# A change to a kernel

A Trainium2 kernel in Tile. Each change is traced through the code before it is run; then its result is given, and at the end why.

## The inputs

From the reference program:

~~~python
D_MODEL = 1024
BATCH = 1
SEQ = 512
DEPTH = 1
CHUNK = 64
D_MIX = D_MODEL
D_MLSTM = D_MIX // 2
N_MLSTM_HEADS = 4
DH_MLSTM = D_MLSTM // N_MLSTM_HEADS
CONV_W = 4
D_GMLP = D_MIX - D_MLSTM
N_GMLP_GROUPS = 8
DG_GMLP = D_GMLP // N_GMLP_GROUPS
GMLP_BLOCK = 128
D_IN = 4 * D_MLSTM + 2 * N_MLSTM_HEADS + 2 * D_GMLP
N_EXPERT_GROUPS = 4
EXPERTS_PER_GROUP = 8
N_EXPERTS = N_EXPERT_GROUPS * EXPERTS_PER_GROUP
TOP_K = 2
D_FF_EXPERT = 512
MOE_BLOCK = 128
EPS = 1e-6
DEPTH_2 = 2
N_MIXERS = 2
N_HGRN_LAYERS = (DEPTH_2 + 1) // 2
N_ATTN_LAYERS = DEPTH_2 // 2
HGRN_EXPAND = 128
HGRN_HEADS = D_MODEL // HGRN_EXPAND
HGRN_KEY_DIM = HGRN_EXPAND
HGRN_VAL_DIM = D_MODEL // HGRN_HEADS
HGRN_QK_WIDTH = HGRN_HEADS * HGRN_KEY_DIM
HGRN_V_WIDTH = HGRN_HEADS * HGRN_VAL_DIM
HGRN_IN_WIDTH = 2 * HGRN_QK_WIDTH + 2 * HGRN_V_WIDTH
HGRN_CHUNK = 64
ATTN_HEAD_DIM = 128
DILATED_GROUPS = ((128, 1), (512, 4), (2048, 16))
HEADS_PER_GROUP = 4
N_GROUPS = len(DILATED_GROUPS)
def setup_inputs(seed=0):
    out = dict(first_inputs(seed))
    for name, value in second_inputs(seed + 1).items():
        if name != "x":
            out[name + "_2"] = value
    return out
def setup_inputs(seed=0):
    import zlib
    import numpy as np
    out = dict(_drawn_inputs(seed))
    spreads = {}
    factors = {'b_igate': 64.0,
     'g_gmlp_v': 128.384,
     'b_spatial': 200.0,
     'b_router_group': 3.001,
     'b_router_expert': 3.042,
     'norm_mix_2': 3.174,
     'norm_ffn_2': 3.084,
     'hgrn_lb_logits_2': 2.816,
     'hgrn_out_norm_2': 4.092,
     'final_norm_2': 7.119}
    for name, (base, spread) in spreads.items():
        noise = np.random.default_rng([zlib.crc32(name.encode()), seed]).standard_normal(out[name].shape)
        drawn = base * np.exp(spread * noise) if base else spread * noise
        out[name] = __import__('jax').numpy.asarray(drawn.astype(out[name].dtype))
    for name, factor in factors.items():
        out[name] = (out[name] * factor).astype(out[name].dtype)
    return out
~~~

## The kernel

This version passes the check below. Parts that the changes do not touch are left out, as marked.

~~~python
from contextlib import ExitStack
import math
import numpy as np
import concourse.bass as bass
import concourse.tile as tile
from concourse import mybir
import concourse._compat as _compat
def _warn_once_fixed(msg, *args, **kwargs):
    pass
_compat.warn_once_per_call_stack = _warn_once_fixed
_compat.log.warn_once_per_call_stack = _warn_once_fixed
FT = mybir.dt.float32
# ... lines 13 to 24 left out
class Kern:
    def __init__(s, tc, a):
        s.tc, s.nc, s.a = tc, tc.nc, a
        s.slot = 0
# ... lines 29 to 51 left out
    def evac_split(s, H, L, src, g=None, eng=None, then=None):
        eng = eng or s.nc.vector
        if g is None:
            return s.nc.scalar.copy(H, src), eng.tensor_sub(L, src, H.bitcast(FT))
# ... lines 56 to 64 left out
    def wload(s, src, parts=None, w=None):
# ... lines 66 to 70 left out
        if tag is None:
            w = []
            for i, nm in enumerate(("wH", "wL")):
                t = s.whl.tile([128, 1024], FR, name=nm)
                t = t.bitcast(FT)
                w.append(t)
# ... lines 77 to 81 left out
        if parts is not None:
            for i in range(2):
                parts[i].append((to[i], src[:, i * 1024:(i + 1) * 1024]))
# ... lines 85 to 114 left out
    def transpose_rows(s, h, i, x, halves=(0, 4)):
        nc = s.nc
        for k in halves:
            ps = s.ps.tile([128, 4, 128], FT, name="aux")
            for kk in range(4):
                nc.tensor.transpose(ps[:, kk, :], h[:, i, (k + kk) * 128:(k + kk + 1) * 128], s.ident)
# ... lines 121 to 165 left out
    def spread(s, rc, pool, then=None):
        ps = s.ps.tile([128, 4, 128], FT, name="aux")
        for i in range(4):
            t = s.nc.tensor.transpose(ps[:, i], rc[:, i:i + 1].to_broadcast([128, 128]), s.ident)
# ... lines 170 to 172 left out
        s.nc.scalar.copy(rb, ps.rearrange("p a b -> p (a b)"))
# ... lines 174 to 187 left out
    def dense(s, units, act, token_major, ks=None, blocks=False, g=None, order=None, pre=None):
        nc = s.nc
        out = []
        for _ in range(4):
            o = s.pm.tile([128, 512], FT, name="mm")
            out.append(o)
# ... lines 194 to 203 left out
        for k, j in order or [(k, j) for k in range(n) for j in range(4)]:
# ... lines 205 to 215 left out
            for p, (l, r) in enumerate(ops):
                s.mms.append(nc.tensor.matmul(out[j], l, r, start=(seen[j] == 0 and p == 0),
# ... lines 218 to 227 left out
    def out_rows(s, h, w, act, k0=0, rc=None):
# ... lines 229 to 231 left out
        for i in range(4):
            js = slice(i * 128, (i + 1) * 128)
            for n in range(2):
                o = s.pm.tile([128, 512], FT, name="mm")
# ... lines 236 to 241 left out
    def out_tiles(s, h, ws, act, rc=None):
        W = [[s.wsplit(w, u) for u in range(2)] for w in ws]
        aH, aL = act
        for i in range(4):
            js = slice(i * 128, (i + 1) * 128)
            for n in range(2):
                o = s.pm.tile([128, 512], FT, name="mm")
# ... lines 249 to 265 left out
def mixer(s, h, later):
# ... lines 267 to 271 left out
    for i in range(4):
        nc.sync.dma_start(h[:, i], a["x"][i * 128:(i + 1) * 128])
        if i in (0, 3):
            Wv.append(s.wload(a["w_in"][len(Wv)]))
# ... lines 276 to 324 left out
    gp = s.pm.tile([128, 512], FT, name="mm")
# ... lines 326 to 350 left out
    for J in range(4):
# ... lines 352 to 360 left out
        nc.tensor.transpose(pc[:, J, :], cb, s.ident[0:4, 0:4])
        nc.tensor.transpose(pc[:, 4 + J, :], M[:, 128 * J:128 * J + 128], s.ident[0:4, 0:4])
        rowA.append(rs)
# ... lines 364 to 368 left out
    for hd in range(4):
        PT = []
        for J in range(4):
# ... lines 372 to 380 left out
            pt = s.wk.tile([128, n], FT, name=f"pt{J}")
            v.scalar_tensor_tensor(pt, S[:, :n], 128.0 ** -0.5, E[:, :n], op0=OP.mult, op1=OP.mult)
            PT.append(pt)
# ... lines 384 to 394 left out
    for i in range(4):
        nc.scalar.activation(vg[:, i], o[i], AF.Gelu_apprx_tanh, scale=rc[:, i:i + 1])
        sq = s.wk.tile([128, 512], FT, name="t2")
        nc.scalar.activation(sq, vg[:, i], AF.Square, accum_out=vss[:, i:i + 1])
    vr = s.rsqrt(vss, 1.0 / 512, 4)
    for i in range(4):
        v.scalar_tensor_tensor(vg[:, i], vg[:, i], vr[:, i:i + 1], gv, op0=OP.mult, op1=OP.mult)
    u = cst.tile([128, 4, 512], FT, name="u")
    o = s.dense(unit_list([s.wload(a["w_in"][10 + i]) for i in range(2)]), x, True, g=g1)
    for i in range(4):
        nc.scalar.activation(u[:, i], o[i], AF.Gelu_apprx_tanh, scale=rc[:, i:i + 1])
    aq = cst.tile([128, 4, 4], FT, name="aq")
    v.tensor_scalar(aq, nq, -1.0, None, op0=OP.mult)
    v.tensor_tensor(aq, aq, nq, op=OP.max)
    v.tensor_tensor(aq, aq, eM, op=OP.max)
    v.reciprocal(aq, aq)
    zss = cst.tile([128, 4, 4], FT, name="zss")
    zz = so
    for i in range(4):
        sq = s.wk.tile([128, 512], FT, name="t2")
        nc.scalar.activation(sq, zz[:, i], AF.Square)
        v.tensor_reduce(zss[:, i], sq.rearrange("p (g c) -> p g c", g=4), axis=AX.X, op=OP.add)
    v.tensor_mul(zss, zss, aq)
    v.tensor_mul(zss, zss, aq)
    zr = s.rsqrt(zss.rearrange("p a b -> p (a b)"), 1.0 / 128, 16)
    v.tensor_mul(zr, zr, aq.rearrange("p a b -> p (a b)"))
    for i in range(4):
        v.tensor_mul(z[:, i], z[:, i], zr[:, 4 * i:4 * i + 4, None].to_broadcast([128, 4, 128]))
    for g in range(8):
        gs = slice(g * 64, (g + 1) * 64)
        mx = s.ps.tile([128, 4, 64], FT, name="aux")
        nc.tensor.matmul(mx, wsp[:, g], vg[:, :, gs], start=True, stop=True)
        v.scalar_tensor_tensor(u[:, :, gs], mx, bs[:, g:g + 1], u[:, :, gs], op0=OP.add, op1=OP.mult)
    gss = cst.tile([128, 4, 8], FT, name="gss")
    for i in range(4):
        sq = s.wk.tile([128, 512], FT, name="t2")
        nc.scalar.activation(sq, u[:, i], AF.Square)
        v.tensor_reduce(gss[:, i], sq.rearrange("p (g c) -> p g c", g=8), axis=AX.X, op=OP.add)
    gr = s.rsqrt(gss.rearrange("p a b -> p (a b)"), 1.0 / 64, 32)
    for i in range(4):
        v.tensor_mul(u[:, i].rearrange("p (g c) -> p g c", g=8), u[:, i].rearrange("p (g c) -> p g c", g=8),
                     gr[:, 8 * i:8 * i + 8, None].to_broadcast([128, 8, 64]))
    def y_T(src, k0):
        for e in range(4):
            ps = s.ps.tile([128, 512], FT, name="aux")
            for i in range(4):
                nc.tensor.transpose(ps[:, i * 128:(i + 1) * 128], src[:, i, e * 128:(e + 1) * 128], s.ident)
            s.evac_split(yT[0][:, k0 + e], yT[1][:, k0 + e], ps, gy[:, k0 + e:k0 + e + 1])
    def out_part(k0):
        for n in range(2):
            s.out_half(h, n, s.wload(a["w_out"][(k0 // 4) * 2 + n]), yT, [k0, k0 + 1, k0 + 2, k0 + 3], tiles=(k0 == 4 and n == 1))
    yT = s.split_x()
    y_T(zz, 0)
    out_part(0)
    y_T(u, 4)
    out_part(4)
def pack_mixer(I):
    c = np.ascontiguousarray
    w = I["w_in"][0]
    def half(cols):
        return c(w[:, cols].reshape(2, 4, 128, 512).transpose(0, 2, 1, 3).reshape(2, 128, 2048))
    order = [slice(1024, 1536), slice(0, 512), slice(512, 1024), slice(1536, 2048), slice(2568, 3080), slice(2056, 2568)]
    d = {}
    d["w_in"] = np.concatenate([half(o) for o in order])
    wif = np.zeros((128, 8, 128), np.float32)
    wif[:, :, 0:4] = w[:, 2048:2052].reshape(8, 128, 4).transpose(1, 0, 2)
    wif[:, :, 32:36] = w[:, 2052:2056].reshape(8, 128, 4).transpose(1, 0, 2)
    d["w_if"] = wif
    d["b_if"] = c(np.stack([I["b_igate"][0], I["b_fgate"][0]], 1))
    d["conv"] = c(I["conv_qk"][0].reshape(4, 8, 128).transpose(2, 1, 0))
    d["g_y"] = c(np.concatenate([I["g_mlstm_out"][0], I["g_gmlp_out"][0]]).reshape(8, 128).T)
    d["g_gmlp_v"] = I["g_gmlp_v"][0]
    d["norm1_g"] = c(I["norm1_g"][0].reshape(8, 128).T)
    d["b_sp"] = c(I["b_spatial"][0].T)
    d["w_sp"] = c(I["w_spatial"][0].transpose(2, 0, 1))
    wo = I["w_out"][0].reshape(2, 4, 128, 2, 512).transpose(0, 3, 2, 1, 4)
    d["w_out"] = c(wo.reshape(4, 128, 2048))
    e = np.zeros((36, 4, 128), np.float32)
    for i in range(4):
        e[i, i] = e[32 + i, i] = 1
# ... lines 475 to 481 stand in the diff
    wr = rt.tile([128, 8, 36], FT, name="wr")
    nc.scalar.dma_start(wr, a["w_rt"])
    brt = rt.tile([128, 36], FT, name="brt")
    nc.scalar.dma_start(brt, bass.AP(tensor=a["b_rt"].tensor, offset=a["b_rt"].offset, ap=[[0, 128], [1, 36]]))
    tab = rt.tile([128, 3, 128], FT, name="tab")
    nc.scalar.dma_start(tab, a["moe_tab"])
    io = rt.tile([128, 512], FT, name="io")
    nc.scalar.dma_start(io, a["iota512"])
    order = rt.tile([128, 2, 128], BF, name="order")
    starts = rt.tile([128, 32], BF, name="starts")
    nc.gpsimd.memset(order[:, 1], 1.0)
    nc.gpsimd.tensor_copy(order[:, 0], tab[:, 2])
    nc.gpsimd.tensor_scalar(starts, tab[:, 0, 0:32], 1.0 / 128, None, op0=OP.mult)
    for k in range(8):
        v.tensor_scalar(wr[:, k], wr[:, k], g2[:, k:k + 1], None, op0=OP.mult)
    nc.gpsimd.memset(s.sd, 0.0)
    nc.gpsimd.tensor_copy(s.sd[:, :, 1], tab[:, 1, 0:4])
    nc.gpsimd.tensor_scalar(s.sd[:, :, 5], tab[:, 1, 0:4], -1024.0, None, op0=OP.add)
    return g2, wr, brt, tab, io, order, starts
def moe(s, h, tables, early):
    nc, a, tc = s.nc, s.a, s.tc
    v = nc.vector
    mo, wk, late, sd = s.mo, s.wk, s.late, s.sd
    g2, wr, brt, tab, io, order, starts = tables
    row = tab[:, 0]
    eid, movable, twice = row[:, 32:64], tab[:, 1, 32:64], tab[:, 1, 64:96]
    strict, ones = order[:, 0], order[:, 1]
    def T(name, *shape, p=128, dt=FT):
        t = mo.tile([p, *shape], dt, name=name)
        return t
    def features(other):
        return (late if other else s.rt).tile([128, 8, 128], FT, name="xg", bufs=1)
    first = [s.pm.tile([128, 4, 128], FT, name="gu", bufs=2) for _ in range(2)]
    rc = s.small.tile([128, 4], FT, name="rc", bufs=2)
    def columns(i):
        xt = features(i == 3)
        if i == 3:
            s.row_scales(h, rc, i)
        pt = []
        for k in (0, 4):
            ps = s.ps.tile([128, 4, 128], FT, name="aux")
            for kk in range(4):
                pt.append(nc.tensor.transpose(ps[:, kk, :], h[:, i, (k + kk) * 128:(k + kk + 1) * 128], s.ident))
            if k and i == 3:
                v.tensor_copy(xt[:, 4:8], ps)
            else:
                nc.scalar.copy(xt[:, k:k + 4], ps)
# ... lines 529 to 535 stand in the diff
    def in_order(*groups):
        for g, n in zip(groups, groups[1:]):
            for m in n:
                s.after(m, g[-1])
    lg, pen, l1 = T("lg", 4, 36), T("pen", 4, 4), T("l1", 4, 32)
    A = T("A", 4, 32, dt=BF)
    E = T("E", 2, 4, 32)
    gm, m1, m2, sm = T("gm", 4), T("m1", 4), T("m2", 4), T("sm", 3, 4)
    gl = lg[:, :, 0:4]
    def choose(i, pl):
        c = slice(i, i + 1)
        def maximum(x, powers, m, e, f):
            v.tensor_reduce(m[:, c], x, axis=AX.X, op=OP.max)
            v.scalar_tensor_tensor(e, x, m[:, c], powers, op0=OP.is_equal, op1=OP.mult, accum_out=sm[:, f, c])
        def first(out, e, f, op):
            v.tensor_scalar(out, e, 2.0, sm[:, f, c], op0=OP.mult, op1=op)
        l, p = l1[:, i], pen[:, i]
        v.scalar_tensor_tensor(lg[:, i], pl, rc[:, c], brt, op0=OP.mult, op1=OP.add)
        maximum(gl[:, i], row[:, 96:100], gm, p, 0)
        first(p, p, 0, OP.is_le)
        v.scalar_tensor_tensor(l.rearrange("p (g e) -> p g e", g=4), p[:, :, None].to_broadcast([128, 4, 8]), -1e30,
                               lg[:, i, 4:36].rearrange("p (g e) -> p g e", g=4), op0=OP.mult, op1=OP.add)
        for r, m in enumerate((m1, m2)):
            e = E[:, r, i]
            maximum(l, row[:, 64:96], m, e, 1 + r)
            first(e, e, 1 + r, OP.is_gt)
            if r == 0:
                v.scalar_tensor_tensor(l, e, -2e30, l, op0=OP.mult, op1=OP.add)
        return v.tensor_add(A[:, i], E[:, 0, i], E[:, 1, i])
    eg, pg, d, q = T("eg", 4, 4), T("pg", 4), T("d", 4), T("q", 4)
    def weigh(then, ranked):
        s.after(v.tensor_tensor(eg, gl, gm[:, :, None].to_broadcast([128, 4, 4]), op=OP.subtract), then)
        s.after(nc.scalar.activation(eg, eg, AF.Exp), ranked)
        s.after(v.tensor_sub(d, m2, m1), then)
        s.after(nc.scalar.activation(d, d, AF.Exp), ranked)
        s.after(nc.scalar.copy(sd[:, :, 0], rc), ranked)
        def rest(then):
            first = wk.tile([128, 4, 32], FT, name="first", tag="pq", bufs=1)
            v.tensor_tensor(first, E[:, 0], eid[:, None, :].to_broadcast([128, 4, 32]), op=OP.mult)
            v.tensor_reduce(sd[:, :, 2], first, axis=AX.X, op=OP.add)
            s.after(v.tensor_reduce(pg, eg, axis=AX.X, op=OP.add), then)
            v.scalar_tensor_tensor(q, d, 1.0, pg, op0=OP.add, op1=OP.mult)
            v.reciprocal(q, q)
            v.tensor_mul(sd[:, :, 4], q, d)
            v.tensor_sub(sd[:, :, 3], q, sd[:, :, 4])
        return rest
    rank = T("rank", 5, 32)
    slot, sq = T("slot", 2, 4), T("sq", 5, 2, 4)
    xs = [T(f"xs{i}", 1024) for i in range(2)]
    for x in xs:
        nc.gpsimd.memset(x, 0.0)
    def onehots():
        return wk.tile([128, 4, 128], FT, name="oh", bufs=2)
    oh = onehots()
    def place(i):
        p = s.pm.tile([128, 2, 32], FT, name="dn", bufs=4)
        for j in range(i + 1):
            t = nc.tensor.matmul(p[:, 0], strict if j == i else ones, A[:, j], start=(j == 0), stop=(j == i))
            s.after(t, s.turned)
        if i == 3:
            for j in range(4):
                nc.tensor.matmul(p[:, 1], ones, A[:, j], start=(j == 0), stop=(j == 3))
        c = nc.scalar.copy(rank[:, i], p[:, 0])
        if i == 3:
            c = nc.scalar.copy(rank[:, 4], p[:, 1])
        for e in range(2):
            r = v.scalar_tensor_tensor(oh[:, i, 64 * e:64 * e + 64], io[:, 0:64], rank[:, i, e:e + 1],
                                       A[:, i, e:e + 1].to_broadcast([128, 64]), op0=OP.is_equal, op1=OP.mult)
        return r, c
    def side_of(oh, then=None):
        ps = s.pm.tile([128, 16], FT, name="dn", bufs=4)
        for i in range(4):
            s.turned = nc.tensor.matmul(ps, oh[:, i], sd[:, i], start=(i == 0), stop=(i == 3))
            if then:
                s.after(s.turned, then)
        k = wk.tile([128, 16], FT, name="kept", bufs=3)
        nc.scalar.copy(k, ps)
        return k
    def at_slots(sl, cols, n):
        oh = onehots()
        for i in range(4):
            for j in range(0, 128, n):
                o = oh[:, i, j:j + n]
                v.tensor_scalar(o, cols, sl[:, 0, i:i + 1], None, op0=OP.is_equal)
                v.scalar_tensor_tensor(o, cols, sl[:, 1, i:i + 1], o, op0=OP.is_equal, op1=OP.add)
        return oh
    def in_pair(p):
        return at_slots(sq[:, p // 4], io[:, 128 * (p % 4):128 * (p % 4) + 128], 128)
    def prepare(p, oh, then):
        side = side_of(oh, then)
        at = wk.tile([128, 1], I32, name="at", bufs=2)
        v.tensor_scalar(at, side[:, 5:6], 1024.0, None, op0=OP.add)
        nc.gpsimd.indirect_dma_start(xs[p % 2], None, s.rows, bass.IndirectOffsetOnAxis(ap=at, axis=0),
                                     bounds_check=511, oob_is_err=False)
        return side
    def pick(i):
        for k in range(8):
            t = nc.tensor.matmul(first[k // 4][:, k % 4], h[:, i, k * 128:(k + 1) * 128], oh[:, i],
                                 start=(i == 0 and k % 4 == 0), stop=(i == 3), skip_group_check=True)
            s.after(t, s.turned)
        s.turned = t
    out = s.mms
    pls, pt, mm = [], [], []
    for i in range(4):
        nc.gpsimd.dma_start(s.rows[i * 128:(i + 1) * 128], h[:, i])
        xt, t = columns(i)
        pt.append(t)
# ... lines 643 to 656 stand in the diff
        key, e0, hit, fl = T("key", 32), T("e0", 1), T("hit", 32), T("fl", 1)
        r = v.scalar_tensor_tensor(key, cn, float(CAP), eid, op0=OP.is_gt, op1=OP.mult)
        s.after(r, last)
        v.tensor_reduce(e0, key, axis=AX.X, op=OP.max)
        v.scalar_tensor_tensor(hit, eid, e0, movable, op0=OP.is_equal, op1=OP.mult, accum_out=fl)
        mv, by = T("mv", 32), T("by", 1)
        v.tensor_scalar(by, e0, -1.0, float(TWICE), op0=OP.mult, op1=OP.add)
        v.scalar_tensor_tensor(mv, twice, fl, hit, op0=OP.mult, op1=OP.subtract)
        v.tensor_scalar(mv, mv, by, -1.0, op0=OP.mult, op1=OP.mult)
        v.tensor_add(mv, eid, mv)
        nb, oe, ob = T("nb", 32), T("oe", 32), T("ob", 32)
        past = wk.tile([128, 32, 512 // CAP - 1], FT, name="past", tag="pq", bufs=1)
        v.tensor_tensor(past, cn[:, :, None].to_broadcast([128, 32, 512 // CAP - 1]),
                        row[:, None, 1:512 // CAP].to_broadcast([128, 32, 512 // CAP - 1]), op=OP.is_gt)
        v.tensor_reduce(nb, past, axis=AX.X, op=OP.add)
        v.tensor_sub(nb, nb, hit)
        v.tensor_tensor_scan(oe, io[:, 1:2].to_broadcast([128, 32]), nb, 0.0, op0=OP.mult, op1=OP.add)
        v.tensor_sub(ob, oe, nb)
        c = T("c", 4, 32)
        g, d1, d2, base = (c[:, k] for k in range(4))
        v.tensor_scalar(d1, ob, float(CAP), -float(NB * CAP), op0=OP.mult, op1=OP.add)
        v.tensor_mul(g, d1, hit)
        v.scalar_tensor_tensor(d2, hit, -float(CAP), g, op0=OP.mult, op1=OP.add)
        v.tensor_sub(d1, d1, g)
        v.tensor_scalar(base, mv, float(CAP), None, op0=OP.mult)
        v.scalar_tensor_tensor(d1, d1, float((NE + NB - 1) * CAP), base, op0=OP.add, op1=OP.subtract)
        x, t1, t2 = rank[:, 0:4], l1, T("t2", 4, 32)
        def wide(y):
            return y[:, None].to_broadcast([128, 4, 32])
        v.scalar_tensor_tensor(t1, x, float(CAP), wide(d1), op0=OP.is_ge, op1=OP.mult)
        v.scalar_tensor_tensor(t2, x, float(2 * CAP), wide(d2), op0=OP.is_ge, op1=OP.mult)
        v.tensor_add(t1, t1, t2)
        v.tensor_add(t1, t1, x)
        v.tensor_add(t1, t1, wide(base))
        q = wk.tile([128, 2, 4, 32], FT, name="pq", tag="pq", bufs=1)
        v.tensor_mul(q, E, t1[:, None].to_broadcast([128, 2, 4, 32]))
        f = wk.tile([128, 2, 4], FT, name="pf", bufs=1)
        v.tensor_reduce(f, q, axis=AX.X, op=OP.add)
        last = v.tensor_tensor(sq, f[:, None].to_broadcast([128, 5, 2, 4]),
                               tab[:, 1, 100:105, None, None].to_broadcast([128, 5, 2, 4]), op=OP.subtract)
        s.after(v.tensor_scalar(slot, f, -float(NE * CAP), None, op0=OP.add), last)
        ei = T("ei", NB + 1 + NE, p=1, dt=I32)
        r = v.tensor_copy(ei[:, NB + 1:], mv[0:1])
        s.after(r, last)
        s.after(v.tensor_copy(ei[:, NB:NB + 1], oe[0:1, 31:32]), last)
        ef = T("ef", NB)
        pairs = T("pairs", 16)
        m2_ = mv.rearrange("p (g b) -> p g b", b=2)
        s.after(v.tensor_copy(pairs[0:64], m2_[0:64, :, 0]), last)
        s.after(v.tensor_copy(pairs[64:128], m2_[64:128, :, 1]), last)
        def blocks(then):
            b1 = late.tile([128, NB, 32], FT, name="b1", tag="ot", bufs=2)
            b2 = late.tile([128, NB, 32], FT, name="b2", tag="ot", bufs=2)
            bb = row[:, 100:100 + NB, None].to_broadcast([128, NB, 32])
            s.after(v.tensor_tensor(b1, ob[:, None, :].to_broadcast([128, NB, 32]), bb, op=OP.is_le), then)
            s.after(v.tensor_tensor(b2, oe[:, None, :].to_broadcast([128, NB, 32]), bb, op=OP.is_gt), then)
            v.tensor_mul(b1, b1, b2)
            v.tensor_tensor(b1, b1, eid[:, None, :].to_broadcast([128, NB, 32]), op=OP.mult)
            v.tensor_reduce(ef, b1, axis=AX.X, op=OP.add)
            v.tensor_copy(ei[:, 0:NB], ef[0:1])
        return ei, ef, mv, pairs, blocks, last
    def aside(side, m, e):
        ax = wk.tile([128, 3], FT, name="ax", bufs=3)
        v.tensor_copy(ax[:m, 0:2], side[:m, 0:2])
        v.scalar_tensor_tensor(ax[:m, 2:3], side[:m, 2:3], e, side[:m, 3:4], op0=OP.is_equal, op1=OP.mult)
        v.tensor_add(ax[:m, 2:3], ax[:m, 2:3], side[:m, 4:5])
        return ax
    def gains(xg, k, ps, m):
        return v.tensor_tensor(xg[:, k:k + 4, :m], ps[:, :, :m], g2[:, k:k + 4, None].to_broadcast([128, 4, m]), op=OP.mult)
    def turn(x, side, e, odd, between):
        xg = features(odd)
        for k in (0, 4):
            ps = s.ps.tile([128, 4, 128], FT, name="aux")
            then = s.turned
            for kk in range(4):
                s.turned = nc.tensor.transpose(ps[:, kk], x[:, (k + kk) * 128:(k + kk + 1) * 128], s.ident)
                s.after(s.turned, then)
            for kk in range(4):
                nc.scalar.activation(xg[:, k + kk], ps[:, kk], AF.Copy, scale=g2[:, k + kk:k + kk + 1])
            if not k:
                r = between()
        return xg, aside(side, 128, e), r
    def prepare_over(oh, then=None):
        side = side_of(oh, then)
        at = wk.tile([128, 1], I32, name="at", bufs=2)
        v.scalar_tensor_tensor(at, side[:, 5:6], 2.0, tab[:, 1, 110:111], op0=OP.mult, op1=OP.add)
        x = wk.tile([128, 512], FT, name="xo", tag="pq", bufs=1)
# ... lines 744 to 749 left out
    def turn_over(x, side, e):
# ... lines 751 to 753 left out
        for k in range(4):
            s.turned = nc.tensor.transpose(ps[:, k], x[:, k * 128:(k + 1) * 128], s.ident)
# ... lines 756 to 759 left out
    def hidden(pg_, pu, ax, m, between=None):
# ... lines 761 to 764 left out
        pt = s.ps.tile([128, 4, 128], FT, name="aux")
        for f in range(4):
            s.turned = nc.tensor.transpose(pt[:, f, :m], sg[:m, f * 128:(f + 1) * 128], s.ident[:m, :m])
# ... lines 768 to 770 left out
        nc.scalar.copy(hT[:, :, :m], pt[:, :, :m])
# ... lines 772 to 779 left out
    def scatter(n, y, ot, m, then=None, add_then=None):
        for i in range(4):
            pc = s.pm.tile([128, 512], FT, name="dn", bufs=4)
# ... lines 783 to 797 left out
    def gate_up():
        return [s.pm.tile([128, 512], FT, name="gu", bufs=2) for _ in range(2)]
    def mlp(cur, W, extra, then, midway):
# ... lines 801 to 819 left out
        for n in range(2):
            pd = s.pm.tile([128, 512], FT, name="dn", bufs=4)
# ... lines 822 to 827 left out
            y.append(weighted(pd, ax, 128))
# ... lines 829 to 837 left out
    def fold_pair(inner):
        if inner:
            return [late.tile([64, 512], FT, name="fold", tag="ot", bufs=2) for _ in range(2)]
        return [s.junk.tile([64, 512], FT, name="fold", tag="junk"), wk.tile([64, 512], FT, name="fold", tag="pq", bufs=1)]
    def fold(ps, t):
        nc.scalar.copy(t, ps[64:128])
        v.tensor_add(t, ps[0:64], t)
        return t
    def half_sums(xg, part, w, t):
        ps = s.pm.tile([128, 512], FT, name="dn", bufs=4)
        for k in range(4):
            for b in range(2):
                m = nc.tensor.matmul(ps[64 * b:64 * b + 64], xg[:, k + 4 * b, :CAP], part(w, b, k),
                                     start=(k == 0), stop=(k == 3))
        return fold(ps, t), m
    def rest(gu, ax, part, inner=False):
        hT, ot = hidden(*gu, ax, CAP, flush)
        room = fold_pair(inner)
        for n in range(2):
            pd = s.pm.tile([128, 512], FT, name="dn", bufs=4)
            for f in range(2):
                for b in range(2):
                    nc.tensor.matmul(pd[64 * b:64 * b + 64], hT[:, f + 2 * b, :CAP], part(2, n, f + 2 * b),
                                     start=(f == 0), stop=(f == 1))
            scatter(n, weighted(fold(pd, room[n]), ax, CAP), ot, CAP)
    def loads(E2):
        W = [([None] * 2, [None] * 2, [None] * 2) for _ in range(2)]
        def load(w, hf, b, e):
            src = a[("w_gate", "w_up", "w_down")[w]][bass.ds(e, 1), hf].rearrange("a p n -> p (a n)")
            W[b][w][hf] = s.wload(src)
        return W, [lambda w=w, hf=hf, b=b, e=e: load(w, hf, b, e)
                   for w in range(3) for hf in range(2) for b, e in enumerate(E2)]
    def overflow_block(it):
        hot = wk.tile([128, NB], FT, name="hot", bufs=1)
        eb = wk.tile([128, 1], FT, name="eb", bufs=1)
        v.scalar_tensor_tensor(hot, row[:, 100:100 + NB], count, ef, op0=OP.is_equal, op1=OP.mult, accum_out=eb)
        v.tensor_scalar(count, count, 1.0, None, op0=OP.add)
        now = wk.tile([128, 2, 4], FT, name="now", bufs=1)
        v.tensor_copy(now, slot)
        v.tensor_scalar(slot, slot, -float(CAP), None, op0=OP.add)
        e = nc.values_load(ei[0:1, bass.ds(it, 1)], engines=(ET.SP,), min_val=0, max_val=NE - 1,
                           skip_runtime_bounds_check_because=why)
        xo, ao = turn_over(*prepare_over(over_slots(now)), eb[0:CAP])
        pieces = []
        def part(w, hf, k):
            t = late.tile([128, 512], FR, name="piece", tag=("yH", "yL")[len(pieces) % 2], bufs=2)
            t = t.bitcast(FT)
            pieces.append(t)
            src = a[("w_gate", "w_up", "w_down")[w]][bass.ds(e, 1), hf].rearrange("a p n -> p (a n)")
            nc.sync.dma_start(t, src[:, k * 512:(k + 1) * 512])
            return t
        room = fold_pair(True)
        rest([half_sums(xo, part, w, room[w])[0] for w in range(2)], ao, part, True)
    def expert(j):
        return nc.values_load(ei[0:1, j:j + 1], engines=(ET.SP,), min_val=0, max_val=NE - 1,
                              skip_runtime_bounds_check_because=why)
    why = "sums of one-hots over the experts"
    ahead = len(s.slots) - 12
    W, ls = loads((0, 1))
    for l in ls:
        l()
    W1, ls = loads((2, 3))
    for l in ls[:ahead]:
        l()
    xg = features(False)
    with tc.high_priority(offset=400):
        for k, ps in enumerate(first):
            gains(xg, 4 * k, ps, 128)
    ei, ef, places, pairs, blocks, last = slots(placed)
    weigh_rest(last)
    count = T("count", 1)
    v.memset(count, 0.0)
    cur = [xg, None]
    oh, oh0 = in_pair(1), oh
    side = None
    extra = nx = xo = s.done = None
    for p in range(16):
        if p == 15:
            s.slots, s.slot = s.slots[:-len(s.own)], s.slot % len(s.slots)
        E2 = nx
        if p < 15:
            nx = [expert(NB + 3 + 2 * p + b) for b in range(2)] if p else (2, 3)
        if p == 1:
            W = W1
            for l in ls[ahead:]:
                l()
        elif p:
# ... lines 925 to 931 stand in the diff
                overflow_block(it)
        over = 2 * p + 2 == TWICE
        if over:
            oh = over_slots(sq[:, 4])
        elif 0 < p < 14:
            oh = in_pair(p + 2)
        def then():
            if p == 15:
                return None, None
            r = turn(xs[(p + 1) % 2], side, pairs[:, p + 1:p + 2], p % 2 == 0,
                     lambda: prepare(p + 2, oh if p else in_pair(2), s.turned) if p < 14 else None)
            return r, turn_over(*xo, places[0:CAP, TWICE:TWICE + 1]) if over else None
        def midway(w, k, t):
            nonlocal side, oh, xo
            if p == 0 and (w, k) == (0, 3):
                cur[1] = aside(side_of(oh0, t), 128, pairs[:, 0:1])
            if p == 0 and (w, k) == (1, 1):
                side = prepare(1, oh, t)
            if p == 2 and (w, k) == (0, 0):
                blocks(s.added)
            if over and (w, k) == (1, 3):
                xo = prepare_over(oh, t)
                oh = in_pair(p + 2)
        cur, x = mlp(cur, W, extra, then, midway)
        if p < 15:
            cur, side = cur[:2], cur[2]
        extra = x
    early()
    flush()
def pack_moe(I):
    c = np.ascontiguousarray
    d = {}
    for n in ("w_gate", "w_up"):
        d[n] = c(I[n][0].reshape(32, 2, 4, 128, 512).transpose(0, 1, 3, 2, 4).reshape(32, 2, 128, 2048))
    d["w_down"] = c(I["w_down"][0].reshape(32, 4, 128, 2, 512).transpose(0, 3, 2, 1, 4).reshape(32, 2, 128, 2048))
    d["w_rt"] = c(np.concatenate([I["w_router_group"][0], I["w_router_expert"][0]], 1).reshape(8, 128, 36).transpose(1, 0, 2))
    d["b_rt"] = np.concatenate([I["b_router_group"][0], I["b_router_expert"][0]])
    d["norm2_g"] = c(I["norm2_g"][0].reshape(8, 128).T)
    t = np.zeros((128, 3, 128), np.float32)
    t[:, 0, 0:32] = 64 * np.arange(32)
    t[:, 0, 32:64] = np.arange(32)
    t[:, 0, 64:96] = 2.0 ** (7 - np.arange(32) % 8)
    t[:, 0, 96:100] = 2.0 ** (3 - np.arange(4))
    t[:, 0, 100:116] = np.arange(16)
    t[:, 1, 0:4] = np.arange(128)[:, None] + 128 * np.arange(4)
    t[:, 1, 36:64] = 1
    t[:, 1, 100:105] = (0, 512, 1024, 1536, (NE + NB) * CAP)
    t[:, 1, 110] = 2048 + np.arange(128) // 64
    t[:, 1, 64 + TWICE] = 1
    t[:, 2] = np.triu(np.ones((128, 128)), 1)
    d["moe_tab"] = t
    d["iota512"] = np.tile(np.arange(512, dtype=np.float32), (128, 1))
    return d
def ffn(s, h, gain, w_in, w_dn):
    nc, v = s.nc, s.nc.vector
    x, rc = s.norm_x(h)
    rb = s.spread(rc, s.hp)
    def up_chunk(c):
        H = s.hp.tile([128, 4, 512], FR, name="hidH", bufs=2)
        L = s.hp.tile([128, 4, 512], FR, name="hidL", bufs=2)
        n = 4 if c < 5 else 2
        sg = s.hp.tile([128, 4, 512], FT, name="sg", bufs=2)
        p = s.dense(unit_list([s.wload(w_in[4 * c + i]) for i in range(2)]), x, False, g=gain)
        for j in range(n):
            v.tensor_mul(sg[:, j], p[j], rb)
            nc.scalar.activation(sg[:, j], sg[:, j], AF.Silu)
        if c < 5:
            u = s.dense(unit_list([s.wload(w_in[4 * c + 2 + i]) for i in range(2)]), x, False, g=gain)
        else:
            u = p[2:]
        for j in range(n):
            v.tensor_mul(sg[:, j], u[j], sg[:, j])
            s.evac_split(H[:, j], L[:, j], sg[:, j])
        return H, L
    def down_chunk(c, hid):
        if c == 4:
            whl, s.whl, s.wbufs = s.whl, s.hp, 4
            s.out_tiles(h, [s.wload(w_dn[2 * c + n]) for n in range(2)], hid, rc)
            s.whl, s.wbufs = whl, 3
        elif c < 5:
# ... lines 1012 to 1041 left out
def hgrn(s, h, gain, x, rc):
    nc, v, a = s.nc, s.nc.vector, s.a
    cst, wk, hp = s.hc, s.wk, s.hp
    lt = cst.tile([128, 3, 8], FT, name="lt")
    nc.scalar.dma_start(lt, a["lb"])
    lm = cst.tile([128, 8], FT, name="lm")
    s.after(v.tensor_tensor(lm, lt[:, 0], lt[:, 1], op=OP.max), s.xdone)
    v.tensor_tensor(lm, lm, lt[:, 2], op=OP.max)
    v.tensor_sub(lt, lt, lm[:, None, :].to_broadcast([128, 3, 8]))
    nc.scalar.activation(lt, lt, AF.Exp)
    ls = cst.tile([128, 8], FT, name="ls")
    v.tensor_add(ls, lt[:, 1], lt[:, 2])
    oml = cst.tile([128, 8], FT, name="oml")
    v.tensor_add(lm, ls, lt[:, 0])
    v.reciprocal(lm, lm)
    lb = cst.tile([128, 8], FT, name="lb")
    v.tensor_mul(lb, lt[:, 0], lm)
# ... lines 1059 to 1068 left out
    for i in range(4):
        t = cst.tile([128, 4, 128], FT, name=f"pair{i}")
        nc.gpsimd.memset(t[64:128, :, 0:64], 0.0)
        pairs.append(t)
    def load(c):
        return [s.wload(a["hgrn_w"][2 * c + i]) for i in range(2)]
    def features(u):
# ... lines 1076 to 1082 left out
        if Y:
            yT.append(finish(Y.pop()))
        hd = []
        for j in range(2):
# ... lines 1087 to 1094 left out
            hd.append([None, kt, None, b])
# ... lines 1096 to 1121 left out
    def scores(q, k, ck, b):
# ... lines 1123 to 1133 left out
        for lv, w in enumerate((1, 2, 4, 8, 16, 32, 64)):
# ... lines 1135 to 1144 left out
            if w == 32:
# ... lines 1146 to 1150 left out
                for p in range(2):
                    rows = slice(64 * p, 64 * p + 32)
                    nc.scalar.copy(A[rows, :, 32:64], ps[rows, :, 32:64])
# ... lines 1154 to 1156 left out
            else:
# ... lines 1158 to 1160 left out
                nc.scalar.copy(P[0:64, :, 64:128], ps[0:64])
                nc.scalar.copy(P[0:64, :, 0:64], A[0:64])
                nc.scalar.copy(P[64:128, :, 64:128], A[64:128])
# ... lines 1164 to 1177 left out
        for p0 in (0, 3):
# ... lines 1179 to 1182 left out
            nc.scalar.copy(C[:, p0:p0 + 3], ps)
# ... lines 1184 to 1189 left out
        for I in range(4):
# ... lines 1191 to 1200 left out
    def finish(Y):
        yT = hp.tile([128, 2, 512], FR, name="hyH", bufs=2), hp.tile([128, 2, 512], FR, name="hyL", bufs=2)
        for j in range(2):
            ps = s.ps.tile([128, 4, 128], FT, name="aux")
            for i in range(4):
                nc.tensor.transpose(ps[:, i], Y[j][:, i], s.ident)
# ... lines 1207 to 1211 left out
    for u in range(4):
# ... lines 1213 to 1218 left out
        Y.append([read(j, S[j], vt, gs, ss) for j in range(2)])
# ... lines 1220 to 1224 left out
def attn(s, h, gain, x, rc):
    nc, v, a = s.nc, s.nc.vector, s.a
    cst, wk, hp = s.hc, s.wk, s.hp
# ... lines 1228 to 1238 left out
    pt = s.ps.tile([128, 4, 128], FT, name="aux")
    for r in range(4):
        nc.tensor.transpose(pt[:, r], rb.rearrange("p (u r) -> p r u", r=4)[:, r], s.ident)
    v.tensor_copy(rp, pt[:, :, 0])
    def rope(ps, dst):
        t = wk.tile([128, 512], FT, name="t2", bufs=s.t2)
        nc.scalar.copy(t[0:64], ps[64:128])
        nc.scalar.copy(t[64:128], ps[0:64])
# ... lines 1247 to 1287 left out
    def turn(g, j, S):
        nk = 2 if g == 0 else 1
        for e in range(nk):
            ps = s.ps.tile([128, 4, 128], FT, name="aux")
            n0 = 1 if (nk == 2 and e == 0) else 0
            for n in range(n0, 4):
                nc.tensor.transpose(ps[:, n], S[:, n, e], s.ident)
            t = hp.tile([128, 4, 128], FT, name="PT", tag="s2", bufs=s.s2)
            nc.scalar.copy(t[:, n0:], ps[:, n0:])
            PT[g, j, e] = t
    for g in range(3):
        qk = []
        for kind in range(2):
            i0 = (kind * 3 + g) * 2
            o = s.dense(unit_list([s.wload(a["attn_w"][i0 + i]) for i in range(2)]), x, False, g=gain)
            for j in range(4):
# ... lines 1304 to 1306 left out
                qk.append(t)
# ... lines 1308 to 1314 left out
    for st, src in (("m", mx), ("l", ls)):
        for g in range(3):
            ps = s.ps.tile([128, 512], FT, name="aux")
            for n in range(4):
                nc.tensor.transpose(ps[0:4, n * 128:(n + 1) * 128], src[:, g, n], s.ident)
            t = hp.tile([4, 512], FT, name="row", tag="s2", bufs=s.s2)
            if g == 0:
                nc.scalar.copy(t, ps[0:4])
            else:
                nc.scalar.copy(t.rearrange("p (u r) -> p r u", r=4), ps[0:4].rearrange("p (r u) -> p r u", r=4))
# ... lines 1325 to 1342 left out
    for g in range(3):
# ... lines 1344 to 1347 left out
        for i in range(4):
            t = hp.tile([128, 512], FT, name="vt", tag="s2", bufs=s.s2)
            nc.scalar.activation(t, o[i], AF.Copy, scale=(rc if g == 0 else rp)[:, i:i + 1])
            vt.append(t)
        V.append(vt)
    for g in range(3):
# ... lines 1354 to 1359 left out
        for j in range(4):
# ... lines 1361 to 1363 left out
            nc.scalar.copy(bc, pb)
# ... lines 1365 to 1381 left out
def pack_blk2(I):
# ... lines 1383 to 1396 left out
    for l in range(2):
# ... lines 1398 to 1401 left out
        ps.append(half(np.concatenate([w[:, 2560:2816], w[:, 5376:5632]], 1)))
        d[f"ffn_w{l}"] = np.concatenate(ps)
        ps = [out(wd[512 * q:512 * q + 512]) for q in range(5)]
        ps.append(rows(wd[2560:]))
# ... lines 1406 to 1436 left out
def build(tc, a, out):
# ... lines 1438 to 1442 left out
    with ExitStack() as top:
        def pool(c, name, bufs=1, **kw):
# ... lines 1445 to 1455 left out
        s.ident = cst.tile([128, 128], FT, name="ident")
        nc.scalar.dma_start(s.ident, a["ident"])
# ... lines 1458 to 1462 left out
        with ExitStack() as c1:
            s.rt = pool(c1, "rt")
            with ExitStack() as c:
                s.slots = own
                s.xp, s.wk, s.mx = pool(c, "xp1"), pool(c, "wk1", 2), pool(c, "mx")
                s.pm, s.ps = pool(c, "pm1", 5, space=PSUM), pool(c, "ps1", 3, space=PSUM)
                rt = []
                mixer(s, h, lambda: rt.append(tables()))
            with ExitStack() as c:
# ... lines 1472 to 1477 left out
                s.pm, s.ps = pool(c, "pm2", space=PSUM), pool(c, "ps2", 2, space=PSUM)
                def early():
# ... lines 1480 to 1484 left out
                    s.first.append(s.wload(a["hgrn_w"][1]))
# ... lines 1486 to 1494 left out
        s.slots = own
        s.slot = 0
        with ExitStack() as c:
            s.xp = pool(c, "xp3")
            s.pm, s.ps = pool(c, "pm3", 5, space=PSUM), pool(c, "ps3", 3, space=PSUM)
# ... lines 1500 to 1514 left out
def pack(inputs):
    I = {k: np.asarray(v) for k, v in inputs.items()}
    d = {"x": np.ascontiguousarray(I["x"][0]), "ident": np.eye(128, dtype=np.float32)}
# ... lines 1518 to 1535 left out
~~~

## The check

Each version is built for the chip and then run in the instruction-level simulator with its race detector on. The run must end, and the outputs must be finite and agree with the reference within bounds. A version can fail by a data race, a semaphore race, a deadlock, NaN or inf, wrong values, a read of memory that it has not written, or a refusal by the build. The simulator fills memory that was never written with NaN and refuses most reads of bytes that still belong to an earlier tile. Tile gives a tile its slot at its first write; tiles of one tag take their slots in the order in which the code first writes them, while other ready work may be reordered; a deadlock over slots is found when the kernel is built. The race detector takes semaphore waits and drains, with what follows from them, as order. Queue order serves between TensorE's matmuls and transposes, except in the row-tile case below; on another engine it does not order a compute instruction's write after an earlier compute instruction's read, whatever the distance. It also counts as data races, when nothing orders them, two engines on one PSUM bank and 32-partition quadrant, reads included; two matmuls from different row tiles of one tiling mode into one bank and quadrant; and two Pool instructions in which different Q7 cores both read or both write the same 16 partitions, the cores being counted from each operand's start partition. A wait on an engine's compute instruction covers its earlier compute instructions. Most reads of SBUF or PSUM bytes last written under another tensor's name are refused, padding included.

## Change 1, to the kernel above

~~~diff
--- before.py
+++ after.py
@@ -475,7 +475,7 @@
     d["sel36"] = e
     return d
 NE, CAP, NB = 32, 64, 16
-TWICE = 22
+TWICE = 14
 def moe_tables(s):
     nc, a, v, rt = s.nc, s.a, s.nc.vector, s.rt
     g2 = s.col(rt, a["norm2_g"], 8, "g2")
@@ -529,7 +529,14 @@
         return xt, pt
     def logits(i, xt):
         pl = s.ps.tile([128, 36], FT, name="aux") if i < 2 else s.pm.tile([128, 36], FT, name="dn", bufs=4)
-        mm = [nc.tensor.matmul(pl, xt[:, k], wr[:, k], start=(k == 0), stop=(k == 7)) for k in range(8)]
+        if i == 2:
+            lt = s.pm.tile([36, 128], FT, name="dn", bufs=4)
+            mm = [nc.tensor.matmul(lt, wr[:, k], xt[:, k], start=(k == 0), stop=(k == 7)) for k in range(8)]
+            lc = wk.tile([36, 128], FT, name="lc", tag="pq", bufs=1)
+            nc.scalar.copy(lc, lt)
+            mm.append(nc.tensor.transpose(pl, lc, s.ident[0:36, 0:36]))
+        else:
+            mm = [nc.tensor.matmul(pl, xt[:, k], wr[:, k], start=(k == 0), stop=(k == 7)) for k in range(8)]
         if i < 3:
             s.row_scales(h, rc, i)
         return pl, mm
@@ -643,14 +650,18 @@
         p, t = logits(i, xt)
         pls.append(p)
         mm.append(t)
-    in_order(out[:24], pt[0], out[24:36], mm[0], out[36:42], pt[1], out[42:], mm[1], pt[2], pt[3], mm[2], mm[3])
+    in_order(out[:24], pt[0], out[24:36], mm[0], pt[1][:4], out[36:42], pt[1][4:], out[42:], mm[1], pt[2], pt[3], mm[2], mm[3])
     s.turned = mm[3][-1]
     choose(0, pls[0])
-    for i in range(4):
-        placed, ranked = place(i)
-        if i < 3:
-            choose(i + 1, pls[i + 1])
+    choose(1, pls[1])
+    choose(2, pls[2])
+    for i in (0, 2):
+        place(i)
+        placed, ranked = place(i + 1)
+        if not i:
+            choose(3, pls[3])
         pick(i)
+        pick(i + 1)
     weigh_rest = weigh(placed, ranked)
     def slots(last):
         cn = rank[:, 4]
@@ -925,7 +936,7 @@
             W, l_ = loads(E2)
             for l in l_:
                 l()
-        if p == 15:
+        if p == 13:
             flush()
             nrem = nc.values_load(ei[0:1, NB:NB + 1], min_val=0, max_val=NB - 1, skip_runtime_bounds_check_because=why)
             with tc.For_i(0, nrem, 1) as it:
~~~

### Trace

1. Hunks in order.
 - `TWICE` goes from 22 to 14. It feeds the table column `t[:, 1, 64 + TWICE]`, `by`, `over` and `places[0:CAP, TWICE:TWICE + 1]`.
 - `logits(2)` computes a `[36, 128]` product in a new "dn" PSUM tile `lt`, copies it to `lc` (pool `wk`, tag "pq", bufs 1) and transposes it into `pl`.
 - `in_order` puts `pt[1][:4]` ahead of `out[36:42]`.
 - `choose`, `place` and `pick` are regrouped. This touches "dn" slots, `A`, `rank`, `oh` and `first`.
 - The overflow loop moves from p = 15 to p = 13. This touches `slot`, `count`, `ei`, the tags "yH"/"yL"/"ot"/"pq", `xs`, `xg`, and the SP values in `nx`.

2. Does the exchange of experts still work with 14? `mv = twice*fl - hit`, then times `by = 14 - e0` and times -1, then plus `eid`. At position 14 this gives 14 - (14 - e0) = e0. At the hit position it gives e0 + (14 - e0) = 14. With no hit, `fl` = 0 and `mv = eid`. `movable` covers experts 4 to 31, which includes 14. The table is packed from the same constant. If e0 = 14 then `by` = 0 and nothing moves.

3. Which trip prepares the double block? `2 * p + 2 == TWICE` now holds at p = 6 instead of 10. Both are even, so `turn` takes `features(p % 2 == 0)`, the `late` tile, in both cases. Position 14 is the first of pair 7, as 22 was the first of pair 11. `oh = in_pair(8)` reads `sq[:, 2]` and columns 0 to 127 of `io`, in range. p = 6 is above 2, so it does not meet `blocks` on its trip. The block's slot number is x + (NE + NB - 1)*CAP for 64 <= x < 128 and does not contain `TWICE`. The table entry `(NE + NB) * CAP` agrees.

4. Are the new operands legal? `matmul(lt, wr[:, k], xt[:, k])` has stationary `[128, 36]` and moving `[128, 128]`. The result is `wr.T @ xt`, `[36, 128]`, 512 bytes per partition, inside one 2 KiB bank. ScalarE may read PSUM, and the copy covers all 36 partitions of `lc`. The transpose reads `lc [36, 128]` with `ident[0:36, 0:36]` and writes `[128, 36]`, the shape of `pl`. All are fp32 and start at partition 0. Column c of `pl` is logit c of the token, as before. `s.ident` is whole before that, since `columns` already used it.

5. Does the `lt`, `lc`, `pl` chain order itself and leave the banks clean? The copy reads `lt` after k = 7, and the transpose reads `lc` after the copy. `lt` and `pl` are two tiles of a tag with four slots; `pl` is first written by the transpose, which follows the copy, the only reader of `lt`. The PSUM page of the Trainium skill warns of two engines on one bank and quadrant; here PE writes `pl` and `pl3` only after ACT has read `lt`. The transposition is appended to `mm`, so `mm[3]` follows it by `in_order`.

6. Can "dn" with 4 slots starve? First writes go in this order: `lt`, `pl2`, `pl3`, the place(0) tile, the place(1) tile. The fifth takes the slot of `lt`, which is free after the `lc` copy, and that copy depends on nothing in `place`. place(2) can take the slot of `pl2`, whose reader is in `choose(2, pls[2])`, now before place(0). place(3) can take that of `pl3`, read in `choose(3, pls[3])`, written before place(2). None of those readers depends on a later "dn" tile, so there is no cycle.

7. Can "pq" with one slot starve? `lc` is first, and its only reader is the transpose. The next users, `past`, then `q`, then `first` from `weigh_rest`, come after all routing. `lc` takes 512 bytes per partition and `q` takes 1024, so the tag does not grow.

8. `in_order`: does `pt[1][:4]` wait on something behind it? It reads `h[:, 1, 0:512]`. Its PSUM tile is "aux" with two slots. pt[0] takes both, `pl0` takes one after an evacuation, and `pt[1][:4]` takes the other. Its evacuation writes `xg` of `rt` (bufs=1), which still holds the features of row 0 until `mm[0]` is done. `mm[0]` stands before it in the list. The second half needs a slot freed by the first evacuation or by the reader of `pl0`, and `out[36:42]` holds none of these pools' tiles. The one remaining input is row 1 of `h`. The body of `out_half` is left out, but `pt[0]` already stands after `out[:24]`. Twelve matmuls per row tile (four k, three products) would put row 1 within those 24, though the printed lines do not prove it. Even if they did not, the old list had only `out[36:42]` more before `pt[1]`.

9. "aux" for rows 2 and 3 must reuse the slots of `pl0` and `pl1`. The readers are the first instructions of `choose(0)` and `choose(1)`, which need only `rc`, `brt` and the logits. `choose(1)` is now earlier in the code than before, so the wait is no worse.

10. Regrouped trips. i = 0: place(0), place(1), choose(3), pick(0), pick(1). i = 2: place(2), place(3), pick(2), pick(3). place(1) reads `A[:, 0]` and `A[:, 1]`, from choose(0) and choose(1). place(2) reads `A[:, 2]`. place(3) reads `A[:, 3]`, from choose(3) on the first trip. pick(i) reads `oh[:, i]`, written by its own place. The `start=(i == 0 and k % 4 == 0)` matmuls remain in pick(0), and each later pick follows `s.turned`, the last matmul of the one before. So no `first_mm` clears bits in the middle of the sums. `placed, ranked` end as those of place(3), which `slots` and `weigh` need.

11. Overflow at p = 13: are its inputs ready? `blocks` fills `ei[:, 0:NB]` and `ef` at p = 2, and `slot` and `count` are set before the loop over p. Nothing else reads `slot`; the pairs use `sq`. Does it disturb pair 14? `xs[0]` holds the rows gathered for 14, and the block gathers into `xo` instead. Rows come from the DRAM copy `s.rows`, not from `h`, so additions to `h` made early change no later features. The sums into `h` only change order.

12. Tiles live over the loop: `cur` was made at p = 12 in `late`, the same parity as p = 14 made for 15. Any tile that `turn_over` takes thus finds the same `xg` side occupied. `side` for 14 is one of three "kept", and the block takes another. `oh` for 14 is already consumed, and `in_pair(15)` is built after the loop. `flush()` precedes the loop as before. The twelve weight loads of 13 are issued before it, as those of 15 were. Slot trimming stays at p = 15 and touches only later loads. Where "yH"/"yL" are otherwise used is left out.

13. New after the loop: pairs 14 and 15 are still turned. `nx`, loaded on SP before `For_i`, is used after it, and no printed line rewrites those values. `s.turned` may name a transpose in the loop body when `turn` does `s.after(s.turned, then)`. The bodies of `mlp` and `hidden` are left out, so whether an outside instruction is updated first is not visible. Such an edge points backwards in program order and the loop ends first, so it likely forms no cycle. A build refusal of it cannot be shown.

14. Weighing. The riskiest new access is the read of `lc` by the transpose into `pl`, closed by `nc.scalar.copy(lc, lt)` writing all 36 × 128 elements under that name. The moved loop keeps parity and buffers. The residual doubt is the edge of step 13 and the unseen tag users. No fault was found, so a pass is expected.

Verdict before the run: it passes the check (chance of passing: 75 in 100).

### Result

The version passed the check. It also gave the right result on a Trainium2 chip.

## Why change 1 passed

A near version deadlocked:

~~~text
DeadlockException: Deadlock detected!
Tile raw_2455 (needed by I-2456, InstDMACopy from kernel.py::89) is waiting for a slot of tag 'm0' of pool 'raw2' (bufs=1); all of that tag's slots are held by raw_2200.
Tile raw_2457 (needed by I-2458, InstDMACopy from kernel.py::89) is waiting for a slot of tag 'm1' of pool 'raw2' (bufs=1); all of that tag's slots are held by raw_2202.
Tile raw_2459 (needed by I-2460, InstDMACopy from kernel.py::89) is waiting for a slot of tag 'm2' of pool 'raw2' (bufs=1); all of that tag's slots are held by raw_2204.
[cut]
~~~

From that version to this one:

~~~diff
--- before.py
+++ after.py
@@ -651,6 +651,5 @@
         pls.append(p)
         mm.append(t)
-    in_order(out[:24], pt[0], out[24:36], mm[0], pt[1][:4], out[36:42], pt[1][4:], out[42:], mm[1], pt[2], pt[3], mm[2][:8], mm[3][:4], mm[2][8:],
-             mm[3][4:])
+    in_order(out[:24], pt[0], out[24:36], mm[0], pt[1][:4], out[36:42], pt[1][4:], out[42:], mm[1], pt[2], pt[3], mm[2], mm[3])
     s.turned = mm[3][-1]
     choose(0, pls[0])
~~~

The place that could most easily break is the order of `mm[2]` and `mm[3]`. Row 2 now first writes `lt` by its eight matmuls, then `pl2` by the transpose `mm[2][8]`; `mm[3][0]` first writes `pl3`. All three have tag "dn", and Tile gives slots at first write, in code order: `lt`, `pl2`, `pl3`.

In this version `in_order` ends with `mm[2], mm[3]`, so row 3 follows the transpose and agrees with that order. Four slots hold all three tiles.

The near version ended with `mm[2][:8], mm[3][:4], mm[2][8:], mm[3][4:]`. There the transpose must follow `mm[3][3]`, while `mm[3][0]` writes `pl3`, whose slot comes after `pl2`'s, which is given only at the transpose. That closes a cycle. The split was the only difference between the versions.

The printed part of the message names DMA copies from line 89, which is left out here and is probably the weight load, waiting for tags `m0`, `m1` and `m2` of pool `raw2`, held by `raw_2200`, `raw_2202` and `raw_2204`. It does not name the "dn" pair. Those copies are likely downstream: if routing never ends, earlier weights are not released.

The deciding rule is the stated one on slots, applied to the code. The split of `pt[1]` is harmless under it: `pl0`, the two halves and `pl1` keep their "aux" order.

The trace in hindsight. The forecast was right. Steps 5 and 6 hold the deciding facts: `mm[3]` follows the transpose by `in_order`, and first writes go `lt`, `pl2`, `pl3`. Step 6 tested only whether readers free the slots, and never joined the two facts; step 14 then named the `lc` read as the riskiest access. Steps 8, 12 and 13 rested partly on left-out bodies: when row 1 of `h` is finished, other users of "yH"/"yL", and the `s.turned` edge after the loop. The pass settles that these neither deadlock nor are refused in this build.

To carry over. When `in_order` splits one group of TensorE instructions around another, check that the first writes of same-tag tiles still come in the order in which the code writes them, even if free slots remain.
